# A change to a kernel

A Trainium2 kernel in raw Bass. Each change is traced through the code before it is run; then its result is given, and at the end why.

## The inputs

From the reference program:

~~~python
D_MODEL = 1024
BATCH = 1
SEQ = 512
DEPTH = 2
CTX_LEN = 256
GRID_W = 64
HEAD_DIM = 64
N_GROUPS = 4
GROUP_HEADS = D_MODEL // (N_GROUPS * HEAD_DIM)
GW = GROUP_HEADS * HEAD_DIM
D_MIX = N_GROUPS * GW
DIFF_HALF = HEAD_DIM // 2
Q_BLOCK = 128
ROPE_BASE = 10000.0
DECAY_LORA = 64
ICLR_LORA = 64
GATE_LORA = 128
RWKV_GN_EPS = 64e-5
RWKV_COLS = 3 * GW + 2 * DECAY_LORA + 2 * ICLR_LORA + GATE_LORA
GDN_CONV = 3
GDN_CHUNK = 64
GDN_COLS = 4 * GW + 4 * GROUP_HEADS
WIN_H = 8
WIN_W = 16
ATTN_COLS = 3 * GW
IN_COLS = ATTN_COLS + RWKV_COLS + GDN_COLS + ATTN_COLS
PEER_HEADS = 8
PEER_KEYS = 128
PEER_EXPERTS = PEER_KEYS * PEER_KEYS
PEER_QDIM = 256
PEER_HALF = PEER_QDIM // 2
PEER_TOPK = 16
PEER_BLOCK = 128
DN_ALPHA = (2 * DEPTH) ** 0.25
DN_BETA = (8 * DEPTH) ** -0.25
LN_EPS = 1e-5
kernel_name = 'hybrid_diffusion_parallel_groups_peer'
F32 = jnp.float32
~~~

The reference program's inputs, by name, type and shape:

~~~text
x: float32 [1, 512, 1024]
c: float32 [1, 1024]
ctx: float32 [1, 256, 1024]
c_ctx: float32 [1024]
w_ada: float32 [2, 1024, 6144]
b_ada: float32 [2, 6144]
w_in: float32 [2, 1024, 3728]
w_out: float32 [2, 1024, 1024]
ln_mix_g: float32 [2, 1024]
ln_mix_b: float32 [2, 1024]
ln_ffn_g: float32 [2, 1024]
ln_ffn_b: float32 [2, 1024]
diff_lam: float32 [2, 4, 32]
diff_norm_g: float32 [2, 64]
rwkv_mu: float32 [2, 2, 1152]
rwkv_w0: float32 [2, 2, 256]
rwkv_w2: float32 [2, 2, 64, 256]
rwkv_a0: float32 [2, 2, 256]
rwkv_a2: float32 [2, 2, 64, 256]
rwkv_g2: float32 [2, 128, 256]
rwkv_kk: float32 [2, 256]
rwkv_ka: float32 [2, 256]
rwkv_rk: float32 [2, 4, 64]
rwkv_ln_g: float32 [2, 256]
rwkv_ln_b: float32 [2, 256]
gdn_conv: float32 [2, 3, 768]
gdn_a_log: float32 [2, 2, 4]
gdn_dt_bias: float32 [2, 2, 4]
gdn_norm_g: float32 [2, 64]
nat_rpb: float32 [2, 4, 15, 31]
peer_wq: float32 [2, 1024, 2048]
peer_keys: float32 [2, 8, 2, 128, 128]
peer_u: float32 [2, 16384, 1024]
peer_v: float32 [2, 16384, 1024]
~~~

## The kernel

This version passes the check below. Parts that the changes do not touch are left out, as marked.

~~~python
from contextlib import ExitStack, contextmanager
import numpy as np
import concourse.bass as bass
import concourse.mybir as mybir
F32 = mybir.dt.float32
U32 = mybir.dt.uint32
ALU = mybir.AluOpType
ACT = mybir.ActivationFunctionType
X = mybir.AxisListType.X
P = 128
D = 1024
SEQ = 512
# ... lines 13 to 18 left out
HD = 64
HEADS = 4
GW = HEADS * HD
# ... lines 22 to 31 left out
KT = D // P
# ... lines 33 to 36 left out
C = 64
CHUNKS = TOK // C
CTX_CHUNKS = CTX // C
LEVELS = (1, 2, 4, 8, 16, 32)
PH, PK, TOPK = 8, 128, 16
# ... lines 42 to 118 left out
    def link(ins):
        count[0] += 1
        ins.then_inc(sem, 1)
        eng.wait_ge(sem, count[0])
        return ins
# ... lines 124 to 157 left out
def ada_stage(nc, t, s, consts, once, first_rows):
    rounds = 2
    with ExitStack() as es:
# ... lines 161 to 165 left out
        ps = es.enter_context(psum(nc, 0, "ada_ps", [P, rounds, 512]))
        with stage(nc, "cond_in", "once_in", "zeroed", "bias_in", "silu_done", "round_done", "row_done", "rows_out", "w0_in", "w1_in", "first_in") as \
# ... lines 168 to 201 left out
            def _(pe):
                pe.wait_ge(silu_done, 1)
                for a in range(rounds):
                    pe.wait_ge(w_in[a], 16)
                    for k in range(KT):
                        for g in range(4):
                            mm = pe.matmul(ps[32 * g:32 * g + 32, a, 0:256], cond[:, k, :], w[:, a, k, g * 256:(g + 1) * 256], start=(k == 0), stop=(k == KT - 1))
                            if k == KT - 1:
                                mm.then_inc(round_done, 1)
# ... lines 211 to 224 left out
def qk_stage(nc, l, t, s, b, consts):
    with ExitStack() as es:
# ... lines 227 to 230 left out
        ps = es.enter_context(psum(nc, l, "qk_ps", [P, 2, 2, 4, P]))
# ... lines 232 to 234 left out
        with stage(nc, "in0", "in1", "v_in", "lv_in", "rot_ready", "tr_done", "copied", "dots_ready", "exps_ready", "dve_step") as \
# ... lines 236 to 290 left out
            def _(act):
# ... lines 292 to 298 left out
                act.activation(lam[:, 4:6], lam[:, 2:4], ACT.Exp).then_inc(exps_ready, 1)
def attend_stage(nc, l, t, s, b, consts):
# ... lines 301 to 309 left out
    with ExitStack() as es:
# ... lines 311 to 320 left out
        ps = es.enter_context(psum(nc, l, "at_ps", [P, 8, 512]))
# ... lines 322 to 324 left out
        TURN, OUT = 6, 7
        with stage(nc, "scoreA_done", "scoreD_done", "expA_done", "expD_done", "maxA_ready", "maxD_ready", "probsA_ready", "probsD_ready", "bias0_in", "bias1_in",
# ... lines 327 to 393 left out
            def _(pe):
                def score_A(x):
# ... lines 396 to 398 left out
                    for c0 in range(0, keys_of(x), 512):
                        c1 = min(keys_of(x), c0 + 512)
                        for u in range(2):
                            at = 64 * (h % 2) + 32 * u
                            mm = pe.matmul(slotsA[:, u, c0:c1], b["qA"][at:at + 32, h // 2, i * P:(i + 1) * P], b["kA"][at:at + 32, h // 2, c0:c1], start=True, stop=True)
                            if c1 == keys_of(x):
                                mm.then_inc(scoreA_done, 1)
                def score_D(x):
# ... lines 407 to 410 left out
                    for c0 in range(0, keys_of(x), 512):
                        c1 = min(keys_of(x), c0 + 512)
                        mm = pe.matmul(slotD[:, c0:c1], b["qD"][at:at + 64, h // 2, i * P:(i + 1) * P], b["kD"][at:at + 64, h // 2, c0:c1], start=True, stop=True)
                    mm.then_inc(scoreD_done, 1)
# ... lines 415 to 423 left out
                def weigh(x, g):
# ... lines 425 to 430 left out
                    for kt in range(nk):
                        mm = pe.matmul(ps[:, OUT, g * GW + h * HD:g * GW + (h + 1) * HD], pt[:, kt, :], v[:, kt, h * HD:(h + 1) * HD], start=(kt == 0), stop=(kt == nk - 1))
                    mm.then_inc(av_done, 1)
                def ada_round(m):
# ... lines 435 to 437 left out
                    for k in range(KT):
                        for g in range(4):
                            mm = pe.matmul(ada_out[32 * g:32 * g + 32], cond[:, k, :], aw[:, m % 2, k, g * 256:(g + 1) * 256], start=(k == 0), stop=(k == KT - 1))
                            if k == KT - 1:
                                mm.then_inc(ada_done, 1)
# ... lines 443 to 469 left out
            def _(act):
                def exp_A(x):
# ... lines 472 to 474 left out
                    for u in range(2):
                        act.activation(eA[x % 2][:, u, 0:keys_of(x)], slotsA[:, u, 0:keys_of(x)], ACT.Exp, bias=sA[x % 2][:, 1, u:u + 1], scale=SCALE_A,
                                       accum_out=sA[x % 2][:, 2, u:u + 1]).then_inc(expA_done, 1)
                def exp_D(x):
# ... lines 479 to 481 left out
                    act.activation(eD[x % 2][:, 0:keys_of(x)], slotD[:, 0:keys_of(x)], ACT.Exp, bias=sD[x % 2][:, 1, 0:1], scale=1.0,
# ... lines 483 to 658 left out
def inflow_stage(nc, l, t, s, opening, consts):
# ... lines 660 to 677 left out
    with ExitStack() as es:
# ... lines 679 to 697 left out
        ps = es.enter_context(psum(nc, l, "pp_ps", [P, 8, 512]))
        RING_AT, TURN, RAW_W, RAW_A, GSUMS = 4, 0, 1, 2, 3
# ... lines 700 to 709 left out
        with stage(nc, *names, pool_dmas=True) as (block, *sems):
# ... lines 711 to 797 left out
            def _(pool):
                pool.memset(w2[:], 0.0).then_inc(zeroed, 1)
                pool.memset(a2[:], 0.0).then_inc(zeroed, 1)
                for i in range(TILES):
# ... lines 802 to 825 left out
                    pool.sem_inc(tile_gone, 1)
            @block.tensor
            def _(pe):
# ... lines 829 to 835 left out
                def product(r):
# ... lines 837 to 843 left out
                    for k in range(KT):
                        mm = pe.matmul(ps[:, RING_AT + r % 4, lo:hi], uT[:, k, i * P:(i + 1) * P], w[places[load]][:, k, lo:hi], start=(k == 0), stop=(k == KT - 1))
                    mm.then_inc(ring_done, 1)
# ... lines 847 to 870 left out
                def sum_decays(i):
                    pe.wait_ge(gates_ready, 2 * i + 1)
                    for d in range(2):
                        mm = pe.matmul(ps[:, RAW_W, d * GW:(d + 1) * GW], consts["sums"][:, d, :], sg[:, d], start=True, stop=True)
                    mm.then_inc(sums_done, 1)
# ... lines 876 to 891 left out
            def _(act):
# ... lines 893 to 896 left out
                def keep(r):
                    act.wait_ge(ring_done, r + 1)
                    if jobs[r][0] == "norm":
# ... lines 900 to 902 left out
                        for k in range(4 * half, 4 * half + 4):
                            by = mod[:, kind_of(i), :, k:k + 1]
                            kept = act.activation(uT[:, k, i * P:(i + 1) * P], ps[:, RING_AT + r % 4, (k % 4) * P:(k % 4 + 1) * P], ACT.Identity, bias=by[:, 0], scale=by[:, 1])
                        kept.then_inc(ring_kept, 1)
# ... lines 907 to 915 left out
                def squash(i):
                    act.wait_ge(tile_in, 96 * (i + 1))
                    act.wait_ge(abs_ready, i + 1)
                    act.activation(u8, ax, ACT.Exp, scale=-1.0).then_inc(exp_ready, 1)
# ... lines 920 to 945 left out
                def decays(i):
                    act.wait_ge(dec_ready, i + 1)
                    act.activation(egc, cols[:, 0], ACT.Exp).then_inc(gexps_ready, 1)
                    act.activation(egap, gap, ACT.Exp).then_inc(gexps_ready, 1)
                    act.wait_ge(ex_ready, i + 1)
                    act.activation(flat(e_in), ps[:, RAW_W, :], ACT.Exp, scale=DECAY).then_inc(exps_ready, 1)
                    act.activation(flat(e_neg), ps[:, RAW_W, :], ACT.Exp, scale=-DECAY).then_inc(exps_ready, 1)
                    act.activation(flat(e_ex), flat(ex), ACT.Exp, scale=DECAY).then_inc(exps_ready, 1)
                    act.wait_ge(sums_done, 2 * i + 2)
                    act.activation(flat(dec), ps[:, RAW_A, :], ACT.Exp, scale=DECAY).then_inc(exps_ready, 1)
# ... lines 956 to 959 left out
                for r in range(len(jobs) + 8):
# ... lines 961 to 972 left out
                    for i, at in enumerate(prep_at):
                        if i == 0 and r == tile_at[0]:
                            act.wait_ge(params_in, 16 * len(params))
                            act.activation(alog[:], alog[:], ACT.Exp).then_inc(alog_ready, 1)
# ... lines 977 to 985 left out
            def _(v):
                link = chained(v, dve_step)
                def norm(i):
# ... lines 989 to 994 left out
                    v.sem_inc(u_ready, 1)
                def prepare(i):
# ... lines 997 to 1009 left out
                    v.sem_inc(f_ready, 1)
# ... lines 1011 to 1066 left out
                    for d in range(2):
# ... lines 1068 to 1070 left out
                        last = v.tensor_tensor(to_turn(turn_out, d, 3), halves_of(e_in[:, d]), halves_of(r), ALU.mult)
                    v.wait_ge(g_copied, i + 1)
                    link(last)
                    v.sem_inc(out_ready, 1)
# ... lines 1075 to 1082 left out
                    for d in range(2):
# ... lines 1084 to 1089 left out
                        for n, (src, by) in ((5, (gk, egap)), (6, (gval, beta))):
                            last = v.tensor_tensor(as_rows(gout, d, AS_ROWS[1][n]), heads_of(src), heads_bc(by[:, hs]), ALU.mult)
                    link(last)
                    v.wait_ge(gate_ready, i + 1)
                    v.sem_inc(gout_ready, 1)
# ... lines 1095 to 1122 left out
def scan_stats(v, link, x, sq, q, part, var_ready):
# ... lines 1124 to 1126 left out
    elif part == 1:
# ... lines 1128 to 1130 left out
    elif part == 2:
# ... lines 1132 to 1136 left out
def scan_scaled(v, link, x, q, part, lg, lb, gg, rp, gp, y, y_ready):
# ... lines 1138 to 1143 left out
    elif part == 1:
# ... lines 1145 to 1150 left out
def chunk_stage(nc, l, t, s, wq, w_first, lent, consts):
# ... lines 1152 to 1156 left out
    kept = [c for c in range(CHUNKS) if l == 0 or c >= CTX_CHUNKS]
    with ExitStack() as es:
        sb = lambda n, sh: es.enter_context(sbuf(nc, l, "ch_" + n, sh))
        near, joins, eye = sb("near", [P, 2, 2, C]), sb("joins", [P, 6, 2, C]), sb("eye", [P, C])
# ... lines 1161 to 1171 left out
        akt, qk = [[sb(f"{n}{u}", [P, N4, C]) for u in range(3)] for n in ("akt", "qk")]
        rkb = [sb(f"rkb{u}", [P, 2, N4, C]) for u in range(3)]
        diag, near_dd, all_dd = [sb(n, [P, N4, C]) for n in ("diag", "near_dd", "all_dd")]
# ... lines 1175 to 1177 left out
        ps = es.enter_context(psum(nc, l, "ch_ps", [P, 8, 2, N4, C]))
        G_BANKS, B_BANK, S_BANK, O_BANK = (0, 1, 2), (3, 4), (5, 6), 7
        half = lambda x, b: x[b * C:(b + 1) * C]
        over_pairs = lambda x: x.unsqueeze(2).to_broadcast([P, 2, 2, x.shape[-1]])
        by_pair = lambda x: x.rearrange("p (d a) c -> p d a c", d=2)
# ... lines 1183 to 1186 left out
        names = ["masks_in", "zeroed", "diag_ready", "dg_done", "raw_ready", "du_ready", "dd_ready", "ddm_ready", "turned0", "turned1", "at_done", "at0_ready", "at1_ready",
                 "g_done", "g_kept", "m_ready", "begun0", "begun1", "xt0_ready", "xt1_ready", "xs0_ready", "xs1_ready", "xy0_done", "xy1_done", "xy0_ready", "xy1_ready",
# ... lines 1189 to 1191 left out
        with stage(nc, *names, *[f"nat_in{u}" for u in range(SLOTS_IN)]) as (block, *sems):
            (masks_in, zeroed, diag_ready, dg_done, raw_ready, du_ready, dd_ready, ddm_ready, turned0, turned1, at_done, at0_ready, at1_ready,
             g_done, g_kept, m_ready, begun0, begun1, xt0_ready, xt1_ready, xs0_ready, xs1_ready, xy0_done, xy1_done, xy0_ready, xy1_ready,
# ... lines 1195 to 1206 left out
            def store_output(eng, c, k, b):
                n, back = kept.index(c), 11 - c if c < CTX_CHUNKS else 23 - c
# ... lines 1209 to 1211 left out
            def chunk_used(eng, c):
                eng.wait_ge(ds_done, 2 * c + 2)
                if c in kept:
                    eng.wait_ge(o_done, kept.index(c) + 1)
            @block.sync
            def _(sp):
# ... lines 1218 to 1230 left out
                def store(c):
                    if c not in kept:
                        return
                    sp.wait_ge(o_ready, kept.index(c) + 1)
# ... lines 1235 to 1237 left out
                def load_first():
# ... lines 1239 to 1246 left out
                    last = 3 if first < CTX_TILES else used
                    for u in range(2):
                        sp.wait_ge(stored[u], 16 * 8 * len([c for n, c in enumerate(kept) if c <= last and n % 2 == u]))
                    load_scans(sp, s, first, first_row["ys"], y0_in)
                    load_factors(sp, s, first, first_row["rp"], first_row["gp"], first_row["y"], y0_in)
                    for dst, src in (("lg", "rwkv_ln_g"), ("lb", "rwkv_ln_b"), ("gg", "gdn_norm_g")):
                        sp.dma_start(first_row[dst], over_rows(t[src][l])).then_inc(y0_in, 16)
                load_untr(sp, 0, 0)
                load(0)
                sp.dma_start(near[:], t["k_near"]).then_inc(masks_in, 16)
                sp.dma_start(joins[:], t["k_joins"]).then_inc(masks_in, 16)
                for k in range(2):
                    load_untr(sp, 1, k)
                for c in range(1, SLOTS_IN):
                    load(c)
                for c in range(2, SLOTS_IN):
                    for k in range(2):
                        load_untr(sp, c, k)
                for c in range(CHUNKS):
                    if c == CHUNKS - 2:
                        load_first()
                    if c + SLOTS_IN < CHUNKS:
                        for k in range(2):
                            load_untr(sp, c + SLOTS_IN, k)
                    store(c)
                    if c + SLOTS_IN < CHUNKS:
                        load(c + SLOTS_IN)
                    if c < KT:
                        sp.dma_start(wq[:, c], t["peer_wq"][l].rearrange("(k p) n -> p k n", p=P)[:, c]).then_inc(wq_in, 16)
                    elif c == KT:
                        sp.dma_start(w_first, t["w_out"][l].rearrange("(k p) n -> p k n", p=P)[:, 0:2]).then_inc(w_first_in, 16)
                sp.wait_ge(wq_in, 16 * KT)
                sp.wait_ge(w_first_in, 16)
                sp.wait_ge(y0_in, 16 * 11)
                for u in range(2):
                    sp.wait_ge(stored[u], 16 * 8 * (len(kept) // 2))
            @block.gpsimd
            def _(pool):
                for k in range(2):
                    pool.memset(st[k][:], 0.0).then_inc(zeroed, 1)
                pool.wait_ge(masks_in, 64)
                for c in range(CHUNKS):
                    for lev in range(6):
                        for k in range(2):
                            if lev == 0:
                                pool.wait_ge((at0_ready, at1_ready)[k], c + 1)
                                if c >= 2:
                                    pool.wait_ge(xy_done[k], STEPS * (c - 1))
                            pool.tensor_tensor(by_pair(m[k][c % 2][:, lev]), by_pair(at[k][:]), over_pairs(joins[:, lev]), ALU.mult).then_inc(m_ready, 1)
            @block.tensor
            def _(pe):
                of = lambda x: lambda n, b: half(x, b)[:, n, :]
                natural = lambda c, k, q: lambda n, b: half(by_rows(c, k, q), b)[:, n // 2, n % 2, :]
                rows = lambda c, k, q: lambda n, b: half(tp[k][c % 3], b)[:, n, q, :]
                def products(out, *terms):
                    for head in heads:
                        for i, (left, right) in enumerate(terms):
                            mm = pe.matmul(out(*head), left(*head), right(*head), start=(i == 0), stop=(i == len(terms) - 1))
                    return mm
                def output_term(j, left, right, first=False, last=False):
                    for n, b in heads:
                        mm = pe.matmul(of(ps[:, O_BANK, j])(n, b), left(n, b), right(n, b), start=(first and n == 0), stop=(last and n == N4 - 1))
                    return mm
                def differences(c):
                    pe.wait_ge(diag_ready, c + 1)
                    if c:
                        pe.wait_ge(at0_ready, c)
                        pe.wait_ge(at1_ready, c)
                    pe.matmul(ps[:, G_BANKS[1], 0].rearrange("p n c -> p (n c)"), consts["sums"][:, 2, :],
                              diag[:].rearrange("p n c -> p (n c)"), start=True, stop=True).then_inc(dg_done, 1)
                def gram(c, bank, j, left, right):
                    return products(of(ps[:, bank, j]), (rows(c, *left), rows(c, *right)))
                def near_gram(c, k):
                    pe.wait_ge(turned[k], c + 1)
                    if k == 0:
                        pe.wait_ge(raw_ready, c + 1)
                        gram(c, G_BANKS[1], 0, (0, 0), (0, 1))
                    else:
                        gram(c, G_BANKS[1], 1, (1, 1), (1, 2)).then_inc(at_done, 1)
                def first_gram(c, j):
# ... lines 1327 to 1336 stand in the diff
                        gram(c, G_BANKS[2], 0, (0, 2), (0, 3))
                    else:
                        gram(c, G_BANKS[2], 1, (0, 1), (0, 3)).then_inc(g_done, 1)
                def xy_step(c, lev):
                    for k in range(2):
                        pe.wait_ge(xt_ready[k], 6 * c + lev)
                        pe.wait_ge(m_ready, 12 * c + 2 * lev + k + 1)
                        products(of(ps[:, B_BANK[k], 0]), (of(m[k][c % 2][:, lev]), of(xt[k][c % 2]))).then_inc(xy_done[k], 1)
                def z_step(c, lev):
                    for k in range(2):
                        pe.wait_ge(xy_ready[k], STEPS * c + lev)
                        if lev == 1:
                            pe.wait_ge(begun[k], c + 1)
                        else:
                            pe.wait_ge(xs_ready[k], (STEPS - 1) * c + lev - 1)
                        products(of(ps[:, B_BANK[k], 1]), (of(xs[k][c % 2]), of(my[k]))).then_inc(z_done[k], 1)
                def right_side(c, k):
                    if c == 0:
                        pe.wait_ge(zeroed, 2)
                    else:
                        pe.wait_ge(st_ready[k], c)
                    if k == 0:
                        nat_here(pe, c)
                        pe.wait_ge(g_kept, 2 * c + 2)
                        products(of(ps[:, S_BANK[0], 0]), (rows(c, 0, 0), of(st[0])), (of(akt[c % 3]), natural(c, 0, 4))).then_inc(rhs_done, 1)
                    else:
                        products(of(ps[:, S_BANK[1], 0]), (rows(c, 1, 0), of(st[1]))).then_inc(rhs_done, 1)
                def state_output(c, n):
                    if c in kept:
                        if n == 0:
                            if kept.index(c):
                                pe.wait_ge(o_ready, kept.index(c))
                            output_term(0, rows(c, 0, 3), of(st[0]), first=True)
                        elif n == 1:
                            output_term(1, rows(c, 1, 4), of(st[1])).then_inc(so_done, 1)
                        else:
                            output_term(0, of(rkb[c % 3][:, 0]), natural(c, 0, 4))
                def solution(c, k):
                    pe.wait_ge(rhs_ready[k], c + 1)
                    pe.wait_ge(xt_ready[k], 6 * c + 6)
                    products(of(ps[:, S_BANK[k], 0]), (of(xt[k][c % 2]), of(rhs[k]))).then_inc(n_done, 1)
                def state_change(c, k):
                    pe.wait_ge(nn_ready[k], c + 1)
                    if k == 0:
                        products(of(ps[:, S_BANK[0], 0]), (natural(c, 0, 2), natural(c, 0, 4)), (natural(c, 0, 1), of(nn[0]))).then_inc(ds_done, 1)
                    else:
                        products(of(ps[:, S_BANK[1], 0]), (natural(c, 1, 5), of(nn[1]))).then_inc(ds_done, 1)
                def outputs(c):
                    if c in kept:
                        output_term(0, of(rkb[c % 3][:, 1]), of(nn[0]))
                        output_term(1, of(qk[c % 3]), of(nn[1]), last=True).then_inc(o_done, 1)
                for it in range(CHUNKS + 2):
                    a, b, c = it, it - 1, it - 2
                    A, B, S = a < CHUNKS, 0 <= b < CHUNKS, c >= 0
                    if S:
                        right_side(c, 0)
                        right_side(c, 1)
                    if A:
                        differences(a)
                    if B:
                        xy_step(b, 1)
                    if S:
                        state_output(c, 0)
                    if B:
                        z_step(b, 1)
                    if S:
                        state_output(c, 1)
                    if B:
                        xy_step(b, 2)
                    if A:
                        near_gram(a, 0)
                        near_gram(a, 1)
                    if B:
                        z_step(b, 2)
                    if S:
                        state_output(c, 2)
                    if B:
                        xy_step(b, 3)
                    if S:
                        solution(c, 0)
                    if B:
                        z_step(b, 3)
                    if S:
                        solution(c, 1)
                    if B:
                        xy_step(b, 4)
                    if A:
                        first_gram(a, 0)
                        first_gram(a, 1)
                    if S:
                        state_change(c, 0)
                    if B:
                        z_step(b, 4)
                    if S:
                        state_change(c, 1)
                    if B:
                        xy_step(b, 5)
                    if A:
                        last_gram(a, 0)
                        last_gram(a, 1)
                    if B:
                        z_step(b, 5)
                    if S:
                        outputs(c)
            @block.scalar
            def _(act):
                def keep_xy(c, lev):
                    for k in range(2):
                        act.wait_ge(xy_done[k], STEPS * c + lev)
                        act.activation(my[k][:], ps[:, B_BANK[k], 0], ACT.Copy).then_inc(xy_ready[k], 1)
                def decays(c):
                    nat_here(act, c)
                    if c >= 3:
                        act.wait_ge(st_ready[1], c - 2)
                    act.activation(dec1[c % 3][:], col[c % SLOTS_IN][:, 1].rearrange("p d a -> p (d a)"), ACT.Exp).then_inc(dec_ready, 1)
# ... lines 1452 to 1458 stand in the diff
                def keep_solution(c):
                    act.wait_ge(n_done, 2 * c + 1)
                    act.activation(nn[0][:], ps[:, S_BANK[0], 0], ACT.Copy, scale=-1.0).then_inc(nn_ready[0], 1)
                def keep_outputs(c):
                    if c in kept:
                        n = kept.index(c)
                        if n >= 2:
                            act.wait_ge(stored[n % 2], 16 * 8 * (n // 2))
                        act.wait_ge(o_done, n + 1)
                        act.activation(oo[n % 2][:], ps[:, O_BANK], ACT.Copy).then_inc(o_ready, 1)
                load_untr(act, 0, 1)
                for b in range(2):
                    act.dma_start(half(eye, b), t["k_ident"][b * C:(b + 1) * C, b * C:(b + 1) * C]).then_inc(masks_in, 16)
                for it in range(CHUNKS + 2):
                    a, b, c = it, it - 1, it - 2
                    A, B, S = a < CHUNKS, 0 <= b < CHUNKS, c >= 0
                    if S:
                        keep_right(c)
                    if B:
                        keep_xy(b, 1)
                    if A:
                        decays(a)
                    if B:
                        keep_xy(b, 2)
                    if B:
                        keep_xy(b, 3)
                    if S:
                        keep_solution(c)
                    if B:
                        keep_xy(b, 4)
                    if B:
                        keep_xy(b, 5)
                    if S:
                        keep_outputs(c)
                    if it == CHUNKS:
                        act.wait_ge(po_var, 1)
                        act.activation(first_row["rr"][:, 3, :], first_row["rr"][:, 2, :], ACT.Sqrt).then_inc(po_root, 1)
                act.wait_ge(o_ready, len(kept))
                for b in range(2):
                    store_output(act, CHUNKS - 1, 1, b)
            @block.vector
            def _(v):
                link = chained(v, dve_step)
                eye_s = eye[:].unsqueeze(1).to_broadcast([P, N4, C])
                gc = lambda c: col[c % SLOTS_IN][:, 0].rearrange("p d a -> p (d a)").unsqueeze(2).to_broadcast([P, N4, C])
                def turn(c, k):
                    v.wait_ge(untr_in[k][c % 2], 16 * (c // 2 + 1))
                    if c >= 3:
                        v.wait_ge(rhs_done, 2 * (c - 3) + 2)
                        if c - 3 in kept:
                            v.wait_ge(so_done, kept.index(c - 3) + 1)
                    v.transpose(tp[k][c % 3][:].rearrange("p n q (t i) -> p n i q t", i=2),
                                untr[k][c % 2].rearrange("p n (i q e) -> p n i q e", i=2, e=HALF_HD)).then_inc(turned[k], 1)
                def diagonal(c):
                    nat_here(v, c)
                    if c:
                        v.wait_ge(dg_done, c)
                    v.tensor_tensor(diag[:], eye_s, gc(c), ALU.mult).then_inc(diag_ready, 1)
                def differences(c):
                    v.wait_ge(dg_done, c + 1)
                    if c:
                        v.wait_ge(g_kept, 2 * c - 1)
                    v.tensor_tensor(all_dd[:], ps[:, G_BANKS[1], 0], gc(c), ALU.subtract).then_inc(raw_ready, 1)
                    v.wait_ge(raw_ready, c + 1)
                    if c:
                        v.wait_ge(at1_ready, c)
                    v.tensor_scalar(near_dd[:], all_dd[:], 0.0, None, ALU.max).then_inc(du_ready, 1)
                    v.wait_ge(du_ready, 2 * c + 1)
                    v.tensor_scalar(all_dd[:], all_dd[:], 0.0, None, ALU.min).then_inc(du_ready, 1)
                def near_decayed(c):
                    v.wait_ge(at_done, c + 1)
                    if c:
                        v.wait_ge(m_ready, 12 * c)
                    v.tensor_copy(at[0][:], ps[:, G_BANKS[1], 0]).then_inc(at0_ready, 1)
# ... lines 1533 to 1547 stand in the diff
                        if j == 0:
                            link(ins)
                    ins.then_inc(g_kept, 1)
                def begin(c):
                    for k in range(2):
                        v.wait_ge(m_ready, 12 * c + k + 1)
                        if c >= 2:
                            v.wait_ge(z_done[k], STEPS * (c - 1))
                        v.tensor_tensor(xs[k][c % 2][:], eye_s, m[k][c % 2][:, 0], ALU.subtract).then_inc(begun[k], 1)
                    for k in range(2):
                        v.wait_ge(begun[k], c + 1)
                        if c >= 2:
                            v.wait_ge(n_done, 2 * (c - 2) + k + 1)
                        v.transpose(xt[k][c % 2][:], xs[k][c % 2][:]).then_inc(xt_ready[k], 1)
                def join(c, lev):
                    for k in range(2):
                        v.wait_ge(z_done[k], STEPS * c + lev)
                        v.wait_ge(xt_ready[k], 6 * c + lev)
                        v.tensor_tensor(xt[k][c % 2][:], xt[k][c % 2][:], ps[:, B_BANK[k], 1], ALU.subtract).then_inc(xt_ready[k], 1)
                    if lev < STEPS:
                        for k in range(2):
                            v.wait_ge(xt_ready[k], 6 * c + lev + 1)
                            v.transpose(xs[k][c % 2][:], xt[k][c % 2][:]).then_inc(xs_ready[k], 1)
                def right_side(c):
                    v.wait_ge(rhs_done, 2 * c + 2)
                    v.tensor_tensor(by_pair(rhs[1][:]), by_rows(c, 1, 6), by_pair(ps[:, S_BANK[1], 0]), ALU.subtract).then_inc(rhs_ready[1], 1)
                def solved(c):
                    v.wait_ge(n_done, 2 * c + 2)
                    v.tensor_copy(nn[1][:], ps[:, S_BANK[1], 0]).then_inc(nn_ready[1], 1)
                def state(c, k):
                    if k == 0:
                        v.wait_ge(ds_done, 2 * c + 1)
                        link(v.tensor_tensor(st[0][:], st[0][:], ps[:, S_BANK[0], 0], ALU.add))
                        v.tensor_tensor(st[0][:], st[0][:], head_bc(dec_in[c % SLOTS_IN][:]), ALU.mult).then_inc(st_ready[0], 1)
                    else:
                        v.wait_ge(dec_ready, c + 1)
                        v.wait_ge(ds_done, 2 * c + 2)
                        link(v.tensor_tensor(st[1][:], st[1][:], head_bc(dec1[c % 3][:]), ALU.mult))
                        v.tensor_tensor(st[1][:], st[1][:], ps[:, S_BANK[1], 0], ALU.add).then_inc(st_ready[1], 1)
                def first_stats(part):
                    if part == 0:
                        v.wait_ge(y0_in, 16 * 11)
                    scan_stats(v, link, first_row["ys"], first_row["sq"], first_row["rr"], part, po_var)
                def first_scaled(part):
                    if part == 0:
                        v.wait_ge(po_root, 1)
                    scan_scaled(v, link, first_row["ys"], first_row["rr"], part, *[first_row[n] for n in ("lg", "lb", "gg", "rp", "gp", "y")], y0_ready)
                turn(0, 0)
                v.wait_ge(masks_in, 64)
                v.wait_ge(zeroed, 2)
                for it in range(CHUNKS + 2):
                    a, b, c = it, it - 1, it - 2
                    A, B, S = a < CHUNKS, 0 <= b < CHUNKS, c >= 0
                    if A:
                        diagonal(a)
                        if a:
                            turn(a, 0)
                    if S:
                        right_side(c)
                    if it == CHUNKS + 1:
                        first_scaled(0)
                    if A:
                        differences(a)
                        turn(a, 1)
                    if B:
                        join(b, 1)
                    if it == CHUNKS:
                        first_stats(0)
                    if B:
                        join(b, 2)
                    if it == CHUNKS:
                        first_stats(1)
                    if A:
                        near_decayed(a)
                    if B:
                        join(b, 3)
                    if S:
                        solved(c)
                    if it == CHUNKS:
                        first_stats(2)
# ... lines 1628 to 1645 left out
def outflow_stage(nc, l, t, s, b, w_first, w_rest, wq, lent, consts):
# ... lines 1647 to 1651 left out
    with ExitStack() as es:
# ... lines 1653 to 1662 left out
        ps = es.enter_context(psum(nc, l, "mx_ps", [P, 8, 512]))
# ... lines 1664 to 1667 left out
        with stage(nc, *names, *ROUTE_SEMS) as (block, *sems):
# ... lines 1669 to 1728 left out
            def _(pe):
# ... lines 1730 to 1738 left out
                def mix(j):
# ... lines 1740 to 1742 left out
                    for k in range(KT):
                        if j == 0 and k >= 2 and k % 2 == 0:
                            pe.wait_ge(w_in[k // 2], 16)
                        for h in range(2):
                            mm = pe.matmul(ps[:, mix_bank(j) + h, :], yT[j % 2][:, k, :], w(k)[:, h * 512:(h + 1) * 512], start=(k == 0), stop=(k == KT - 1))
                    mm.then_inc(mix_done, 1)
# ... lines 1749 to 1892 left out
DIAGS = 8
# ... lines 1894 to 1899 left out
    link(v.match_replace(out=spare, in_to_replace=vals[:, 0:8], in_values=src, imm_value=-3e38))
# ... lines 1901 to 1924 left out
    b, q, ps, n = r["b"], r["q"], r["ps"], p - r["first"]
# ... lines 1926 to 1933 left out
def route_query(pe, r, p, hp):
    b, q, ps, n, banks = r["b"], r["q"], r["ps"], p - r["first"], r["q_banks"]
# ... lines 1936 to 1940 left out
    for k in range(KT):
        mm = pe.matmul(ps[:, banks[g % len(banks)], x * P:(x + 1) * P], r["wq"][:, k, hp * P:(hp + 1) * P], b["tbT"][:, k, :], start=(k == 0), stop=(k == KT - 1))
    if x == 3:
        mm.then_inc(q["q_done"], 1)
# ... lines 1945 to 1947 left out
def route_scores(pe, r, p, g):
    b, q, ps, n, banks = r["b"], r["q"], r["ps"], p - r["first"], r["s_banks"]
# ... lines 1950 to 1952 left out
    for x in range(4):
        hp = 4 * g + x
        mm = pe.matmul(ps[:, banks[g % len(banks)], x * P:(x + 1) * P], b["qT"][:, g % 2, x, :], b["keys"][:, hp * PK:(hp + 1) * PK], start=True, stop=True)
    mm.then_inc(q["s_done"], 1)
# ... lines 1957 to 1976 left out
def route_exps(act, r, p, heads=slice(0, PH), ready="gap_ready", done="exp_ready", n=None):
    b, q = r["b"], r["q"]
    act.wait_ge(q[ready], p - r["first"] + 1 if n is None else n)
    act.activation(b["ex"][:, heads], b["best"][:, heads], ACT.Exp).then_inc(q[done], 1)
# ... lines 1981 to 1985 left out
def route_norm_last(v, link, r, p):
# ... lines 1987 to 1993 left out
    v.sem_inc(q["tb_ready"], 1)
    v.sem_inc(q["mod_free"], 1)
# ... lines 1996 to 2017 left out
    for x, by in ((first, 4), (second, 2)):
# ... lines 2019 to 2026 left out
def route_extract(v, link, r, hs, n):
# ... lines 2028 to 2035 left out
    elif step == 1:
# ... lines 2037 to 2040 left out
def route_finish(v, link, r, p, hs, slot_ready, exp_ready, n):
# ... lines 2042 to 2047 left out
    v.sem_inc(slot_ready, 1)
# ... lines 2049 to 2053 left out
def route_step(v, link, r, p, n):
# ... lines 2055 to 2058 left out
    elif n == 16:
        route_pair(v, link, r, hs)
    elif n < 25:
        route_best(v, link, r, n - 17)
    elif n == 25:
        route_gaps(v, link, r, hs, q["gap_ready"])
    elif n < 32:
# ... lines 2066 to 2070 left out
def route_part_step(v, link, r, hs, n, scores_kept, slot_ready, exps):
# ... lines 2072 to 2075 left out
    elif n == 2 * nh:
        route_pair(v, link, r, hs)
    elif n < 3 * nh + 1:
        route_best(v, link, r, hs.start + n - 2 * nh - 1)
    elif n == 3 * nh + 1:
        route_gaps(v, link, r, hs, q["half_gap"])
    elif n < 3 * nh + 8:
# ... lines 2083 to 2117 left out
def peer_stage(nc, l, t, s, b, wq, place, lent, consts, out):
# ... lines 2119 to 2124 left out
    with ExitStack() as es:
# ... lines 2126 to 2133 left out
        ps = es.enter_context(psum(nc, l, "pe_ps", [P, 8, 512]))
# ... lines 2135 to 2145 left out
        with stage(nc, *names, *[f"row_in{k}" for k in range(RING)], *ROUTE_SEMS, *AHEAD_SEMS, pool_dmas=True) as (block, *sems):
# ... lines 2147 to 2246 left out
            def _(pe):
                def weigh(n):
# ... lines 2249 to 2253 left out
                    for c in range(2):
                        for rows, to in ((lower, (lower, upper)[c]), (upper, (upper, lower)[c])):
                            mm = pe.matmul(ps[to, y_bank(p) + c, :], diag[rows, n % DIAGS, :], ring_row(n)[rows, D + c * 512:D + (c + 1) * 512],
                                           start=(k == 0), stop=(k == SLOTS - 1))
                    mm.then_inc(pe_used, 1)
                def part_query(j):
# ... lines 2260 to 2262 left out
                    for kt in range(KT):
                        mm = pe.matmul(ps[:, g % 2, j % 4 * P:(j % 4 + 1) * P], wq[:, kt, hp * P:(hp + 1) * P], b["tbT"][:, kt, :], start=(kt == 0), stop=(kt == KT - 1))
                    if j % 4 == 3:
                        mm.then_inc(half_q_done, 1)
                def part_scores(g):
# ... lines 2268 to 2270 left out
                    for x in range(4):
                        hp = 4 * (OUT_GROUPS + g) + x
                        mm = pe.matmul(ps[:, 2 + g % 2, x * P:(x + 1) * P], b["qT"][:, g % 2, x, :], b["keys"][:, hp * PK:(hp + 1) * PK], start=True, stop=True)
                    mm.then_inc(half_s_done, 1)
# ... lines 2275 to 2284 left out
                def ahead_product(n, kt):
# ... lines 2286 to 2292 left out
                    mm = pe.matmul(ps[:, 2 + n % 2, lo:hi], uT[:, kt, j * P:(j + 1) * P], win[c % 2][:, kt, lo:hi], start=(kt == 0), stop=(kt == KT - 1))
                    if kt == KT - 1:
                        mm.then_inc(ahead_done, 1)
# ... lines 2296 to 2318 left out
            def _(act):
# ... lines 2320 to 2342 left out
                def ahead_keep_turned(j, half):
# ... lines 2344 to 2347 left out
                    for kt in range(4 * half, 4 * half + 4):
                        by = amod[:, kind_of(j), :, kt:kt + 1]
                        kept = act.activation(uT[:, kt, j * P:(j + 1) * P], ps[:, half, (kt % 4) * P:(kt % 4 + 1) * P], ACT.Identity, bias=by[:, 0], scale=by[:, 1])
                    kept.then_inc(ahead_kept, 1)
# ... lines 2352 to 2399 left out
            def _(v):
# ... lines 2401 to 2406 left out
                def post(p, part):
                    if part == 0:
# ... lines 2409 to 2411 left out
                        for rows, held in ((lower, upper), (upper, lower)):
                            last = v.tensor_tensor(y[rows, 512:D], ps[held, y_bank(p) + 1, :], gate[held, 512:D], ALU.mult)
                        link(last)
                    elif part == 1:
                        v.wait_ge(res_in, 16 * (p + 1))
                        link(v.scalar_tensor_tensor(z[:], z[:], ALPHA, y[:], ALU.mult, ALU.add))
                    elif part == 2:
                        ln_first(v, link, z, ystats, ymv, y_var)
                    elif part == 3:
                        ln_last(v, link, z[:], z[:], ymv, y_std, p + 1)
                    elif part == 4:
# ... lines 2423 to 2430 left out
                def ahead_norm_last(j):
                    ln_last(v, link, hn[j % 2], hn[j % 2], amv[j % 2], ahead_std, j + 1)
                    v.sem_inc(ahead_u, 1)
# ... lines 2434 to 2466 left out
def build(nc, t, out):
    with ExitStack() as es:
# ... lines 2469 to 2486 left out
        for name, key in (("ident", "k_ident"), ("sums", "k_sums"), ("rows", "k_rows")):
            ap = t[key]
            consts[name] = es.enter_context(nc.sbuf_tensor("c_" + name, list(ap.shape), F32))
        consts["eye"] = es.enter_context(nc.sbuf_tensor("c_eye", [P, HALF], F32))
# ... lines 2491 to 2500 left out
        for l in range(DEPTH):
# ... lines 2502 to 2508 left out
            with sbuf(nc, l, "lent", [P, 2, LENT]) as lent, ExitStack() as kept:
                place = kept.enter_context(sbuf(nc, l, "first_place", [P, 2 * D]))
                w_first = place[:].rearrange("p (k n) -> p k n", k=2)
                chunk_stage(nc, l, t, s, wq, w_first, lent, consts)
                b = route_buffers(nc, l, kept)
# ... lines 2514 to 2550 left out
~~~

## The check

Each version is built for the chip and then run in the instruction-level simulator with its race detector on. The run must end, and the outputs must be finite and agree with the reference within bounds. A version can fail by a data race, a semaphore race, a deadlock, NaN or inf, wrong values, a read of memory that it has not written, or a refusal by the build. The simulator fills memory that was never written with NaN and refuses most reads of bytes that still belong to an earlier tile.

## Change 1, to the kernel above

~~~diff
--- before.py
+++ after.py
@@ -1327,10 +1327,14 @@
                     if j == 0:
                         if c:
                             pe.wait_ge(g_kept, 2 * c - 1)
-                        gram(c, G_BANKS[0], 0, (0, 2), (0, 0))
-                    else:
+                        mm = gram(c, G_BANKS[0], 0, (0, 2), (0, 0))
+                        if c not in kept:
+                            mm.then_inc(g_done, 2)
+                    elif c in kept:
                         gram(c, G_BANKS[0], 1, (1, 2), (1, 3)).then_inc(g_done, 1)
                 def last_gram(c, j):
+                    if c not in kept:
+                        return
                     if j == 0:
                         if c:
                             pe.wait_ge(g_kept, 2 * c)
@@ -1452,7 +1456,10 @@
                     act.wait_ge(du_ready, 2 * c + 1)
                     act.activation(near_dd[:], near_dd[:], ACT.Exp, scale=-1.0).then_inc(dd_ready, 1)
                     act.wait_ge(du_ready, 2 * c + 2)
-                    act.activation(all_dd[:], all_dd[:], ACT.Exp).then_inc(dd_ready, 1)
+                    if c in kept:
+                        act.activation(all_dd[:], all_dd[:], ACT.Exp).then_inc(dd_ready, 1)
+                    else:
+                        act.sem_inc(dd_ready, 1)
                 def keep_right(c):
                     act.wait_ge(rhs_done, 2 * c + 1)
                     act.activation(rhs[0][:], ps[:, S_BANK[0], 0], ACT.Copy).then_inc(rhs_ready[0], 1)
@@ -1533,15 +1540,24 @@
                     v.wait_ge(dd_ready, 2 * c + 1)
                     v.tensor_tensor(at[1][:], ps[:, G_BANKS[1], 1], near_dd[:], ALU.mult).then_inc(at1_ready, 1)
                     v.wait_ge(dd_ready, 2 * c + 2)
+                    if c not in kept:
+                        v.sem_inc(ddm_ready, 1)
+                        return
                     v.tensor_tensor(by_pair(all_dd[:]), by_pair(all_dd[:]), over_pairs(near[:, 1]), ALU.mult).then_inc(ddm_ready, 1)
                 def mask_first(c):
                     v.wait_ge(g_done, 2 * c + 1)
                     v.wait_ge(ddm_ready, c + 1)
                     if c >= 3:
                         chunk_used(v, c - 3)
-                    link(v.tensor_tensor(by_pair(akt[c % 3][:]), by_pair(ps[:, G_BANKS[0], 0]), over_pairs(near[:, 0]), ALU.mult))
+                    masked = v.tensor_tensor(by_pair(akt[c % 3][:]), by_pair(ps[:, G_BANKS[0], 0]), over_pairs(near[:, 0]), ALU.mult)
+                    if c not in kept:
+                        masked.then_inc(g_kept, 2)
+                        return
+                    link(masked)
                     v.tensor_tensor(qk[c % 3][:], ps[:, G_BANKS[0], 1], all_dd[:], ALU.mult).then_inc(g_kept, 1)
                 def mask_last(c):
+                    if c not in kept:
+                        return
                     v.wait_ge(g_done, 2 * c + 2)
                     for j in range(2):
                         ins = v.tensor_tensor(by_pair(rkb[c % 3][:, j]), by_pair(ps[:, G_BANKS[2], j]), over_pairs(near[:, 1]), ALU.mult)
~~~

### Trace

Step 1. The hunks in order.
- `first_gram`: at j == 0 an unkept chunk puts `then_inc(g_done, 2)` on the bank 0 gram. At j == 1 the qk gram runs only for kept chunks.
- `last_gram`: returns for unkept chunks, so bank 2 is not written.
- `decays` (ScalarE): for unkept chunks the second Exp, on `all_dd`, becomes `act.sem_inc(dd_ready, 1)`.
- `near_decayed` (VectorE): for unkept chunks the masking of `all_dd` becomes `v.sem_inc(ddm_ready, 1)`.
- `mask_first`: for unkept chunks `akt` carries `then_inc(g_kept, 2)`, and neither `link` nor the `qk` write follows.
- `mask_last`: returns for unkept chunks, so `rkb` is not written.

Step 2. Where the new arms run. `kept = [c for c in range(CHUNKS) if l == 0 or c >= CTX_CHUNKS]`. With CTX 256 and C 64, CTX_CHUNKS is 4. Layer 0 keeps every chunk and runs the old instructions. In layer 1 chunks 0 to 3 are unkept and chunks 4 onward take the old arms, so the new arms are live.

Step 3. Does `g_done` still add up? Originally there were two increments per chunk, from first_gram(c,1) and last_gram(c,1). Unkept chunk 0 goes 0 to 2 on the last matmul of the bank 0 gram; `mask_first(0)` waits for 1. Chunk 3 goes 6 to 8, and its wait is 7. Chunk 4 then makes 9 and 10; mask_first waits 9 and mask_last waits 10. `gram` returns the `mm` of `products`, so the increment sits on an engine instruction, and matmuls complete in order. The totals agree.

Step 4. Is an increment of 2 legal on a compute instruction? The Trainium skill's overview lists compute semaphores as incrementing by 1. Every printed compute `then_inc` uses 1; DMAs use 16. Whether the builder refuses 2 is not shown. Some risk of a refusal stays, but no printed line decides it.

Step 5. Does `g_kept` add up? `masked.then_inc(g_kept, 2)` gives 2, 4, 6, 8 for chunks 0 to 3. The waits are `2 * c - 1` in first_gram and VectorE `differences` (at c = 4: 7, met by 8), and `2 * c + 2` in `right_side` (at c = 3: 8, exact). The jump occurs only when the `akt` write completes, which includes its read of bank 0, so first_gram(c + 1, 0) cannot overwrite the bank early. Chunk 4 takes it to 9 and 10. No early pass.

Step 6. Does anything read what is now unwritten? `qk[c % 3]` is read only in `outputs`, under `if c in kept`. `rkb` is read in `outputs` and in the third arm of `state_output`, both under the same test. `right_side` reads `akt`, still written. `state_change` reads `natural` and `nn` only. Chunk 4 writes `qk[1]` and `rkb[1]` before its own outputs, under `g_kept` 10. The NaN suspicion fails here.

Step 7. Does dropping `link(masked)` leave a hazard? `link` counts when it is called at build time, so its wait numbers stay consistent when a call is skipped. The next write of `akt[c % 3]` comes at c + 3, behind `chunk_used(v, c - 3)`, which waits `ds_done` 2c + 2 for the earlier chunk; that matmul chain lies behind `g_kept`. Closed.

Step 8. Is `v.sem_inc(ddm_ready, 1)` safe? Its only listed reader is `v.wait_ge(ddm_ready, c + 1)` in mask_first, on the same queue. In an unkept chunk nothing reads the masked `all_dd`. All earlier `ddm_ready` increments in layer 1 are also sequencer increments up to chunk 3, and chunk 4's engine increment comes after them. The count is exact at each wait.

Step 9. Now `act.sem_inc(dd_ready, 1)`. The ScalarE order for chunk 0 of layer 1 is:
- wait `du_ready` 1;
- `act.activation(near_dd[:], near_dd[:], ACT.Exp, scale=-1.0).then_inc(dd_ready, 1)`;
- wait `du_ready` 2;
- `act.sem_inc(dd_ready, 1)`.

The first increment fires at completion of the Exp. The second is attached to no activation. The Trainium skill's PSUM page says a sequencer-only instruction waits only for earlier instructions to be dispatched, so such an increment is no completion signal. Can the wait between them hold it back?

Step 10. `du_ready` 2 comes from VectorE's `tensor_scalar(all_dd[:], all_dd[:], 0.0, None, ALU.min)`, which itself waits only for `du_ready` 1. So the min and the Exp start from the same event and nothing orders the min after the Exp. Both cover 256 fp32 elements per partition. By the skill's ScalarE page the Exp needs about 186 + 0.833 x 256, near 400 ns; an SBUF fp32 tensor_scalar may run at two elements a cycle. The min can finish first, and then `sem_inc` takes `dd_ready` from 0 to 1 with the Exp still in flight.

Step 11. Who waits on that value? VectorE `near_decayed(0)`: `v.wait_ge(dd_ready, 2 * c + 1)`, that is 1, then `at[1] = ps * near_dd`. The wait can be met by the `sem_inc` in place of the Exp's increment, so the read of `near_dd` is not ordered after the Exp's write. The earlier `v.wait_ge(at_done, c + 1)` depends on the PE and on `raw_ready`, not on the Exp, so it orders nothing here. Chunks 1 to 3 repeat it: at c = 2 `dd_ready` starts at 4 and the wait is for 5, with two candidates for the fifth count. In the old code both increments came from activations in one FIFO, so the first count belonged to `near_dd`.

Step 12. Is there a completion wait elsewhere that saves it? Other printed `sem_inc` uses such as `link(last)`, `v.wait_ge(gate_ready, i + 1)`, `v.sem_inc(gout_ready, 1)` wait for the producer before the bare increment. `decays` has no such wait on the Exp. The following wait, `dd_ready` 2c + 2, does need both increments, but it stands after the `at[1]` instruction. This one stays open.

Step 13. Does the removed Exp leave `all_dd` exposed at the next `differences`? VectorE passes `dd_ready` 2c + 2, which is behind `du_ready` 2c + 2, so the min has completed before the next write. No hazard.

Step 14. Weighing. Counts balance, so a hang is not expected, and unwritten tiles are not read. The leading fault is `dd_ready`: a count of 2c + 1 that either the Exp's completion or the bare `act.sem_inc` can give, in chunks 0 to 3 of layer 1. A semaphore race report is forecast, with the unordered `near_dd` read as its data side. In actual timing `at_done` probably arrives late enough for right values, so the detector is what should object. The remaining doubts are whether the simulator treats the bare increment as following the activation, and whether the increment of 2 is accepted.

Verdict before the run: it fails with a semaphore race (chance of passing: 24 in 100).

### Result

The version failed with a semaphore race.

~~~text
SemaphoreRace: DVE (I-40348) waits for semaphore $108 dd_ready >= 1, which can be met by Activation (I-39934) (incremented it to 1) and also by Activation (I-39936) (incremented it to 2): on hardware the wait may pass after either.
~~~

## Trying a fix

Steps 9 to 12 found this fault: $108 dd_ready >= 1 is waited on by DVE I-40348 in near_decayed(0), and is met by Activation I-39934, the near_dd Exp, or by I-39936, the bare act.sem_inc. ScalarE must await that Exp before the bare increment.

~~~diff
--- before.py
+++ after.py
@@ -1460,4 +1460,5 @@
                         act.activation(all_dd[:], all_dd[:], ACT.Exp).then_inc(dd_ready, 1)
                     else:
+                        act.wait_ge(dd_ready, 2 * c + 1)
                         act.sem_inc(dd_ready, 1)
                 def keep_right(c):
~~~

The Exp alone can raise dd_ready to 2c + 1, so the bare increment now follows its completion and remains behind du_ready 2c + 2. Totals are unchanged, and the Exp waits on nothing that the new wait delays, so no deadlock appears. The ddm_ready increments share VectorE's queue with their reader. What remains is a fault the first hid, perhaps around the increments of 2 on g_done and g_kept, whose recounted waits hold. Chance of passing: 88 in 100.

The patched version passed the check.

The run confirms that awaiting the Exp's own count before the bare increment closes the reported race; the patched version was not run on a chip. It cures the fault and keeps the whole change. In chunks 1 to 3 the joins already order the read of `near_dd` after the Exp; there the wait adds only the order of the two `dd_ready` increments, and ScalarE holds its queue until the Exp completes.

## Why change 1 failed

The Trainium skill's PSUM page gives the deciding rule: a sequencer-only increment waits for earlier instructions to be dispatched, not completed. An increment beyond the counted one is safe when it is ordered after the wait or after the increments counted; in chunk 0 the bare one was ordered after neither. Before the change both increments were completions of activations on a strict FIFO engine, so the later one was ordered.

On a chip `near_dd` could be read before the Exp's results land, if the other waits pass early enough; not run.

The trace in hindsight. The forecast before the first run was right. Steps 9, 10 and 12 hold, and so does step 11 for chunk 0. Step 11's "Chunks 1 to 3 repeat it" is false for the wait and for the read of `near_dd`, and so is step 14's "in chunks 0 to 3" for its data side; that either increment can come first in those chunks is true. From chunk 1 on VectorE runs `join(b, 2)` before `near_decayed(a)`. That join waits for `z_done`, the PE's `z_step(b, 2)` waits for `xy_ready`, and ScalarE gives that count in `keep_xy(b, 2)`, an activation that follows `decays(a)` in its FIFO. The Exp has therefore completed before those waits, and only in chunk 0, which has no such join before it, is the read open. Step 5's list of `g_kept` waits also leaves out the `2 * c` of `last_gram`, which the count of 8 meets at c = 4. The patched version keeps the `g_done` and `g_kept` increments of 2, which settles for this check the doubt of steps 4 and 14 about a refusal. The message settles whether the checker takes the bare increment as following the Exp's completion: it does not. Step 14's guess that the values would probably come out right is not settled by the runs.

To carry over. When a branch replaces an engine instruction's completion increment by a bare `sem_inc` on the same semaphore, check that the bare increment is ordered after the increments that an earlier threshold counts, or after the wait for that threshold, since that wait may otherwise be met by the wrong increment.
